# A change to a kernel

A Trainium2 kernel in Tile. Each change is traced through the code before it is run; then its result is given, and at the end why.

## The inputs

From the reference program:

~~~python
D_MODEL = 1024
BATCH = 1
SEQ = 512
DEPTH = 2
DEC_BATCH = 8
DEC_SEQ = 1
PAST_LEN = 4096
PAGE_SIZE = 128
N_MIXERS = 2
N_CHUNK_LAYERS = (DEPTH + N_MIXERS - 1) // N_MIXERS
N_DELTA_LAYERS = DEPTH // N_MIXERS
CHUNK = 128
D_A = 2 * D_MODEL
H_A = 8
HD_A = D_A // H_A
H_B = 8
DK = 128
DV = 128
KEY_DIM = H_B * DK
VAL_DIM = H_B * DV
QKV_DIM = 2 * KEY_DIM + VAL_DIM
B_IN_DIM = QKV_DIM + VAL_DIM + 2 * H_B
CONV_W = 4
DELTA_CHUNK = 64
D_FF = ((8 * D_MODEL + 3 * 256 - 1) // (3 * 256)) * 256
EPS = 1e-6
kernel_name = "hybrid_chunkmlp_gdn_decode_step"
_drawn_inputs = setup_inputs
def setup_inputs(seed: int = 0) -> dict:
    key = jax.random.key(seed)
    ks = jax.random.split(key, 24)
    f32 = jnp.float32
    NA, NB = N_CHUNK_LAYERS, N_DELTA_LAYERS
    def nrm(k, shape, scale):
        return jax.random.normal(k, shape, f32) * scale
    def gain(k, shape):
        return 1.0 + 0.05 * jax.random.normal(k, shape, f32)
    dt = jnp.exp(jax.random.uniform(ks[16], (NB, H_B), f32, math.log(1e-3), math.log(1e-1)))
    return {
        'x_prompt': nrm(ks[0], (BATCH, SEQ, D_MODEL), 1.0),
        'x_sample': nrm(ks[1], (DEC_BATCH, DEC_SEQ, D_MODEL), 1.0),
        'state_delta': nrm(ks[2], (NB, DEC_BATCH, H_B, DK, DV), 0.1),
        'state_conv': nrm(ks[3], (NB, DEC_BATCH, CONV_W - 1, QKV_DIM), 1.0),
        'norm_mix': gain(ks[4], (DEPTH, D_MODEL)),
        'norm_ffn': gain(ks[5], (DEPTH, D_MODEL)),
        'norm_final': gain(ks[6], (D_MODEL,)),
        'a_w_in': nrm(ks[7], (NA, D_MODEL, 2 * D_A), D_MODEL ** -0.5),
        'a_v_norm': gain(ks[8], (NA, D_A)),
        'a_w_spatial': nrm(ks[9], (NA, H_A, CHUNK, CHUNK), 0.5 * CHUNK ** -0.5),
        'a_b_spatial': 1.0 + 0.1 * jax.random.normal(ks[10], (NA, H_A, CHUNK), f32),
        'a_w_out': nrm(ks[11], (NA, D_A, D_MODEL), 0.5 * D_A ** -0.5),
        'b_w_in': nrm(ks[12], (NB, D_MODEL, B_IN_DIM), D_MODEL ** -0.5),
        'b_w_conv': nrm(ks[13], (NB, CONV_W, QKV_DIM), CONV_W ** -0.5),
        'b_a_log': jnp.log(jax.random.uniform(ks[14], (NB, H_B), f32, 1.0, 16.0)),
        'b_dt_bias': dt + jnp.log(-jnp.expm1(-dt)),
        'b_o_norm': gain(ks[15], (NB, DV)),
        'b_w_out': nrm(ks[17], (NB, VAL_DIM, D_MODEL), 0.5 * VAL_DIM ** -0.5),
        'ffn_w_in': nrm(ks[18], (DEPTH, D_MODEL, 2 * D_FF), D_MODEL ** -0.5),
        'ffn_w_out': nrm(ks[19], (DEPTH, D_FF, D_MODEL), 0.5 * D_FF ** -0.5),
    }
def setup_inputs(seed=0):
    import zlib
    import numpy as np
    out = dict(_drawn_inputs(seed))
    spreads = {}
    factors = {'b_o_norm': 3.707}
    for name, (base, spread) in spreads.items():
        noise = np.random.default_rng([zlib.crc32(name.encode()), seed]).standard_normal(out[name].shape)
        drawn = base * np.exp(spread * noise) if base else spread * noise
        out[name] = __import__('jax').numpy.asarray(drawn.astype(out[name].dtype))
    for name, factor in factors.items():
        out[name] = (out[name] * factor).astype(out[name].dtype)
    return out
~~~

## The kernel

This version passes the check below. Parts that the changes do not touch are left out, as marked.

~~~python
from contextlib import ExitStack
import concourse.bass as bass
import concourse.tile as tile
from concourse import mybir
from concourse.masks import make_identity
from concourse._compat import with_exitstack
F32 = mybir.dt.float32
F32R = mybir.dt.float32r
I32 = mybir.dt.int32
AF = mybir.ActivationFunctionType
ALU = mybir.AluOpType
PSUM = bass.MemoryType.PSUM
P = 128
D = 1024
KD = D // P
DA = 2048
DFF = 2816
NF = DFF // P
H = 8
C = 128
NCH = 4
T = 512
NS = 8
TT = T + NS
QKV = 3072
GATE0 = 3072
BA0 = 4096
EPS = 1e-6
EARLY = 2
BIG = 1e30
HALF = ((0, 256), (256, 264))
PARTS = (((0, P), (P, P)), ((0, P), (P, P), (2 * P, NS)))
# ... lines 33 to 40 left out
):
    nc = tc.nc
    cst = ctx.enter_context(tc.tile_pool(name="cst", bufs=1))
    big = ctx.enter_context(tc.tile_pool(name="big", bufs=1))
    wraw = ctx.enter_context(tc.tile_pool(name="wraw", bufs=4))
    wspl = ctx.enter_context(tc.tile_pool(name="wspl", bufs=4))
    t1p = ctx.enter_context(tc.tile_pool(name="t1p", bufs=6))
    t2p = ctx.enter_context(tc.tile_pool(name="t2p", bufs=6))
    sm = ctx.enter_context(tc.tile_pool(name="sm", bufs=2))
    sc = ctx.enter_context(tc.tile_pool(name="sc", bufs=3))
    mmp = ctx.enter_context(tc.tile_pool(name="mmp", bufs=3, space=PSUM))
    axp = ctx.enter_context(tc.tile_pool(name="axp", bufs=3, space=PSUM))
    sxp = ctx.enter_context(tc.tile_pool(name="sxp", bufs=2, space=PSUM))
    uid = [0]
    def nm(s):
        uid[0] += 1
        return f"{s}{uid[0]}"
    def region(i, shape, name, dt=F32):
        return big.tile(shape, dt, tag=f"R{i}", name=nm(name))
    def regions(i, name, dt=F32):
        return big.tile([P, 2, 8 * TT], dt, tag=f"D{i}", name=nm(name))
    def part(t, i, n):
        return t[:, i, :n * P].rearrange("p (a b) -> p a b", a=n)
    def t1(shape=(P, 264)):
        return t1p.tile(list(shape), F32, tag="t1", name=nm("t1_"))
    def t2(shape=(P, 528)):
        return t2p.tile(list(shape), F32, tag="t2", name=nm("t2_"))
    def small(shape, name):
        return sm.tile(list(shape), F32, tag=name, name=nm(name))
    def mmps():
        return mmp.tile([P, 512], F32, tag="mm", name=nm("mm"))
    def axps():
        return axp.tile([P, 512], F32, tag="ax", name=nm("ax"))
    def sxps():
        return sxp.tile([P, 512], F32, tag="sx", name=nm("sx"))
    def sc2():
        return sc.tile([P, 4, P], F32, tag="sc2", name=nm("sc2_"))
    V, S, G, PE = nc.vector, nc.scalar, nc.gpsimd, nc.tensor
    ones = cst.tile([P, P], F32, name="ones")
    G.memset(ones, 1.0)
    mhalf = cst.tile([P, 1], F32, name="mhalf")
    G.memset(mhalf, -0.5)
    warm = cst.tile([P, 1], F32, name="warm")
    S.activation(warm, ones[:, 0:1], AF.Gelu_apprx_tanh)
    ident = cst.tile([P, P], F32, name="ident")
    make_identity(nc, ident)
    def const_load(ap, shape, name):
        t = cst.tile(list(shape), F32, name=name)
        nc.sync.dma_start(t, ap)
        return t
    def rsqrt(s, n, p=P):
        if n <= 4:
            y = sm.tile([P, 4], F32, tag="rs_p", name=nm("rs_p"), bufs=4)[:p, :n]
            G.tensor_tensor(y, s, mhalf[:p].to_broadcast((p, n)), ALU.pow)
            return y
        if n <= 32:
            y = sm.tile([P, 32], F32, tag="rs_y", name=nm("rs_y"), bufs=4)[:p, :n]
            u = sm.tile([P, 32], F32, tag="rs_u", name=nm("rs_u"))[:p, :n]
        else:
            y, u = t1()[:p, :n], t1()[:p, :n]
        yi = y.bitcast(I32)
        V.tensor_scalar(yi, s.bitcast(I32), 1, None, ALU.logical_shift_right)
        V.tensor_scalar(yi, yi, -1, 0x5F1FFFF9, ALU.mult, ALU.add)
        V.scalar_tensor_tensor(u, y, -0.375 * 0.703952253, y, ALU.mult, ALU.mult)
        V.tensor_tensor(u, u, s, ALU.mult)
        V.scalar_tensor_tensor(y, u, 0.375 * 0.703952253 * 2.38924456, y, ALU.add, ALU.mult)
        V.scalar_tensor_tensor(u, y, 64.0 / 9.0, y, ALU.mult, ALU.mult)
        V.tensor_tensor(u, u, s, ALU.mult)
        V.scalar_tensor_tensor(u, u, -10.0 / 3.0, u, ALU.add, ALU.mult)
        V.scalar_tensor_tensor(y, u, 5.0, y, ALU.add, ALU.mult)
        return y
    def load_raw(src, nk, parts=1):
        raw = wraw.tile([P, 8, P], F32, tag="raw", name=nm("raw"))
        n = nk // parts
        for i in range(0, nk, n):
            nc.sync.dma_start(raw[:, i:i + n, :], src[:, i:i + n, :])
        return raw
    def split_w(raw, nk, eng=None, parts=1):
        w = wspl.tile([P, 2, 8, P], F32R, tag="wsp", name=nm("wsp"))
        n = nk // parts
        for i in range(0, nk, n):
            r, hi = raw[:, i:i + n, :], w[:, 0, i:i + n, :]
            S.copy(hi, r)
            (eng or V).tensor_tensor(w[:, 1, i:i + n, :], r, hi.bitcast(F32), ALU.subtract)
        return w
    def weights(src, nk=KD, eng=None):
        return split_w(load_raw(src, nk), nk, eng)
    steps = {}
    done = [0]
    wide = [True]
    def after(n, step):
        steps.setdefault(done[0] + n, []).append(step)
    def mm3(w, nk, act, h, add=True):
        ps = products(w, nk, act, h, add)
        done[0] += 1
        for step in steps.pop(done[0], ()):
            step()
        return ps
    def pin(ins):
        tc.keep_in_program_order(ins)
    def products(w, nk, act, h, add):
        c0, n = HALF[h]
        ps = mmps()
# ... lines 144 to 156 left out
        return ps
    def split_act(tmp, act, k, c0, n, eng=None):
        hi = act[:, 0, k, c0:c0 + n]
        S.copy(hi, tmp)
        (eng or G).tensor_tensor(act[:, 1, k, c0:c0 + n], tmp, hi.bitcast(F32), ALU.subtract)
    class Norm:
        def __init__(self):
            self.acc = sm.tile([P, TT], F32, tag="sqacc", name=nm("sqacc"), bufs=1)
            self.r = None
            self.rest = {}
        def add(self, x, k, h, eng=None, split=False):
            c0, n = HALF[h]
            a = self.acc[:, c0:c0 + n]
            if k == 0:
                S.activation(a, x[:, k, c0:c0 + n], AF.Square)
            else:
                t = t1()[:, :n]
                S.activation(t, x[:, k, c0:c0 + n], AF.Square)
                if split and k == KD - 1:
                    self.rest[h] = t
                    return
                (eng or V).tensor_tensor(a, a, t, ALU.add)
# ... lines 179 to 192 left out
        def finish(self, h, at=1):
            c0, n = HALF[h]
            dg = []
            def reduce():
                r = self.factors(h)
                for i, (o, w) in enumerate(PARTS[h]):
                    dg.append(t1()[:w, :w])
                    V.tensor_scalar(dg[i], ident[:w, :w], r[:w, i:i + 1], None, ALU.mult)
            def spread():
                rb = axps()
                for i, (o, w) in enumerate(PARTS[h]):
                    pin(
                        PE.matmul(rb[:, o:o + w], lhsT=ones[:w, :], rhs=dg[i], start=True, stop=True))
                if self.r is None:
                    self.r = sm.tile([P, TT], F32, tag="rbc", name=nm("rbc"), bufs=1)
                S.copy(self.r[:, c0:c0 + n], rb[:, :n])
            after(at, reduce)
            after(at + 1, spread)
        def scaled(self, ps, h):
            c0, n = HALF[h]
            t = t1()[:, :n]
            V.tensor_tensor(t, ps[:, :n], self.r[:, c0:c0 + n], ALU.mult)
            return t
    class Feed:
        def __init__(self, x, gain, region, name, after=None):
            self.x, self.gain, self.region, self.name, self.after = x, gain, region, name, after
            self.act = self.norm = None
        def __call__(self, k, h, eng=None):
            self.split(k, h)
            self.square(k, h, eng)
        def split(self, k, h):
            if self.act is None:
                self.act = act_pair(self.region, self.name)
                self.norm = Norm()
            c0, n = HALF[h]
            xs = self.x[:, k, c0:c0 + n]
            hi = self.act[:, 0, k, c0:c0 + n]
            gk = self.gain[:, k:k + 1]
            S.activation(hi, xs, AF.Copy, scale=gk)
            V.scalar_tensor_tensor(self.act[:, 1, k, c0:c0 + n], xs, gk, hi.bitcast(F32), ALU.mult, ALU.subtract)
            if self.after:
                self.after(k, h)
        def square(self, k, h, eng=None, at=1):
            self.norm.add(self.x, k, h, V if k >= 6 else eng)
            if k == KD - 1:
                self.norm.finish(h, at)
    def act_pair(i, name):
        return regions(i, name, F32R).rearrange("p a (k t) -> p a k t", k=8)
    def out_proj(w_out, k0, nk, act, x, xin=None, then=None, early=((), ()), halves=(0, 1), tail=2):
        ws, first = dict(early[0]), dict(early[1])
        order = [(j, h) for h in range(2) for j in ws] + [(n, h) for n in range(len(ws), 8 - tail) for h in range(2)]
        for j, h in order + [(j, h) for h in halves for j in range(8 - tail, 8)]:
            if j not in ws:
                ws[j] = weights(w_out[j][:, k0:k0 + nk, :], nk)
            c0, w = HALF[h]
            ps = mm3(ws[j], nk, act, h, False) if h or j not in first else first[j]
            dst = x[:, j, c0:c0 + w]
            V.tensor_tensor(dst, ps[:, :w], (xin(j)[:, c0:c0 + w] if xin else dst), ALU.add)
            if wide[0] and not h:
                V.tensor_tensor(dst, ps[:, w:], dst, ALU.add)
            if then:
                then(j, h)
    ps = mmps()
    for i in range(14):
        PE.matmul(ps[:, :P], lhsT=ones, rhs=ones, start=True, stop=True)
    x = region(0, [P, KD, TT], "x")
    gmix = const_load(g_mix, (P, 2, KD), "gmix")
    raw0 = []
    for h in range(2):
        c0, n = HALF[h]
        for q in range(0, KD, 2):
            nc.sync.dma_start(x[:, q:q + 2, c0:c0 + n], x_in[:, q:q + 2, c0:c0 + n])
            if (h, q) in ((0, 0), (0, 6)):
                raw0.append(load_raw(a_w_in[16 + len(raw0)], KD, 2 if q == 0 else 1))
    gv = const_load(a_gv, (P, 16), "gv")
    w00 = const_load(a_w00.partition_broadcast(P), (P, 16), "w00")
# ... lines 269 to 271 left out
    feed = Feed(x, gmix[:, 0], 1, "hn")
    w0 = []
    for h in range(2):
        for k in range(KD):
            if k in (1, 7) and not h:
                w0.append(split_w(raw0[len(w0)], KD, V, 2 if k == 1 else 1))
            feed.split(k, h)
    hn, norm = feed.act, feed.norm
    misc = region(7, [P, 4160], "misc")
    wsT = misc[:, 0:1024].rearrange("p (g t) -> p g t", g=8)
    bb = misc[:, 1024:2048].rearrange("p (g t) -> p g t", g=8)
    wsm = misc[:, 2048:3072].rearrange("p (g t) -> p g t", g=8)
    nc.sync.dma_start(wsm, a_wsT)
    nc.sync.dma_start(bb, a_b.partition_broadcast(P))
    G.affine_select(wsT, wsm, [[0, 8], [1, C]], ALU.is_ge, 0.0, base=0, channel_multiplier=-1)
    vtm56 = regions(5, "vtm")
    vtm = [vtm56[:, i, :2 * DA].rearrange("p (c d) -> p c d", c=2) for i in range(2)]
    vs = misc[:, 3072:3200].rearrange("p (n b) -> p n b", n=16)
    ssv = small([P, 8, NCH], "ssv")
    def transposed(u, vf):
        for j in range(2):
            G.tensor_copy(vs[:, 2 * u + j, :], vf[j][:, T:TT])
        for c in range(NCH):
            ps = axps()
            for j in range(2):
                PE.transpose(ps[:, j * P:(j + 1) * P], vf[j][:, c * C:(c + 1) * C], ident)
            dst = vtm[c // 2][:, c % 2, u * 256:(u + 1) * 256]
            V.tensor_copy(dst, ps[:, :256])
            S.activation(t1()[:, :256], ps[:, :256], AF.Square, accum_out=ssv[:, u, c:c + 1])
    for u in range(8):
        ws = [weights(a_w_in[16 + 2 * u + j], eng=V) if u else w0[j] for j in range(2)]
        vf = [t2(), t2()]
        order = ((0, 0), (1, 0), (0, 1), (1, 1))
        for j, h in order:
            c0, nn = HALF[h]
            ps = mm3(ws[j], KD, hn, h)
            if u > 1:
                S.activation(vf[j][:, c0:c0 + nn], norm.scaled(ps, h), AF.Gelu_apprx_tanh)
            else:
                V.tensor_copy(vf[j][:, c0:c0 + nn], ps[:, :nn])
        if not u:
            for h in range(2):
                for k in range(KD):
                    feed.square(k, h, V, 1 + 2 * h)
            vf0 = vf
            continue
        if u == 1:
            for v in (vf0, vf):
                for j, h in order:
                    c0, nn = HALF[h]
                    f = v[j][:, c0:c0 + nn]
                    V.tensor_tensor(f, f, norm.r[:, c0:c0 + nn], ALU.mult)
                    S.activation(f, f, AF.Gelu_apprx_tanh)
            transposed(0, vf0)
        transposed(u, vf)
    sv = small([P, NCH], "sv")
    V.tensor_reduce(sv, ssv.rearrange("p u c -> p c u"), mybir.AxisListType.X, ALU.add)
    V.tensor_scalar(sv, sv, 1.0 / DA, EPS, ALU.mult, ALU.add)
    rv = rsqrt(sv, NCH)
    for c in range(NCH):
        v_c = vtm[c // 2][:, c % 2, :]
        if c % 2:
            S.activation(v_c, v_c, AF.Copy, scale=rv[:, c:c + 1])
        else:
            V.tensor_scalar(v_c, v_c, rv[:, c:c + 1], None, ALU.mult)
    sq16 = t1()[:, :128].rearrange("p (n b) -> p n b", n=16)
    G.tensor_tensor(sq16, vs, vs, ALU.mult)
    svs = small([P, NS], "svs")
    V.tensor_reduce(svs, sq16.rearrange("p n b -> p b n"), mybir.AxisListType.X, ALU.add)
    ps = axps()
    PE.matmul(ps[:, :NS], lhsT=ones, rhs=svs, start=True, stop=True)
    V.tensor_scalar(svs, ps[:, :NS], 1.0 / DA, EPS, ALU.mult, ALU.add)
    rvs = rsqrt(svs, NS)
    G.tensor_tensor(vs, vs, rvs[:, None, :].to_broadcast((P, 16, NS)), ALU.mult)
    G.tensor_tensor(vs, vs, gv[:, :, None].to_broadcast((P, 16, NS)), ALU.mult)
    nc.sync.dma_start(chunk_v, vs)
    mixs = misc[:, 3200:3328].rearrange("p (n b) -> p n b", n=16)
    G.tensor_tensor(mixs, vs, w00[:, :, None].to_broadcast((P, 16, NS)), ALU.mult)
    G.tensor_tensor(mixs, mixs, b00[:, :, None].to_broadcast((P, 16, NS)), ALU.add)
    feed = Feed(x, gffn[:, 0], 1, "hf")
    for half in range(2):
        mid = act_pair(3, "mid")
        ws = {}
        for k, h in [(k, h) for k in range(6) for h in range(2)] + [(6, 0), (7, 0), (6, 1), (7, 1)]:
            if True:
                if k not in ws:
                    ws[k] = weights(a_w_in[half * 8 + k])
                n = half * 8 + k
                c0, nn = HALF[h]
                ps = mm3(ws[k], KD, hn, h)
                ug = norm.scaled(ps, h)
                S.activation(ug, ug, AF.Gelu_apprx_tanh)
                px = axps()
                for i in range(2):
                    PE.matmul(px[:, i * C:(i + 1) * C], lhsT=vtm[h][:, i, n * P:(n + 1) * P], rhs=wsT[:, n // 2, :], start=True, stop=True)
                m = t1()
                V.scalar_tensor_tensor(
                    m[:, :256].rearrange("p (c t) -> p c t", c=2), px[:, :256].rearrange("p (c t) -> p c t", c=2),
                    gv[:, n:n + 1], bb[:, n // 2, None, :].to_broadcast((P, 2, C)), ALU.mult, ALU.add)
                if h:
                    G.tensor_copy(m[:, 256:264], mixs[:, n, :])
                V.tensor_tensor(m[:, :nn], m[:, :nn], ug, ALU.mult)
                split_act(m[:, :nn], mid, k, c0, nn)
        out_proj(a_w_out, half * 8, 8, mid, x, then=feed if half else None)
    def ffn(layer, x, feed, then):
        w_in, w_out = f_w_in[layer], f_w_out[layer]
        hf, norm = feed.act, feed.norm
        for c0f, nk in ((0, 8), (8, 8), (16, 6)):
            mid = act_pair(3, "fm")
            for k in range(nk):
                wg = weights(w_in[c0f + k])
                sg = []
                for h in range(2):
# ... lines 385 to 397 left out
    def spill(k, h):
        if h:
            nc.sync.dma_start(x_d[:, k, :], x[:, k, :])
# ... lines 401 to 417 left out
    cs = cst.tile([P, 24, NS], F32, name="cs")
# ... lines 419 to 435 left out
    def stream(n):
        i = order.index(n)
        for j in order[i:i + 2]:
            if j not in ready:
                ready[j] = weights(b_w_in[j], eng=V)
        return ready[n]
    bas = t2()
    for h in range(2):
        c0, nn = HALF[h]
        ps = mm3(wba, KD, hb, h)
        V.tensor_tensor(bas[:16, c0:c0 + nn], ps[:16, :nn], norm.r[:16, c0:c0 + nn], ALU.mult)
    cum = t1()[:, :C]
    G.affine_select(cum, ones, [[1, C]], ALU.is_ge, 0.0, base=0, channel_multiplier=-1)
    ba = small([P, 16, 5], "ba")
    G.memset(ba, 0.0)
    ps = axps()
    for c in range(NCH):
        PE.transpose(ps[:, c * 16:(c + 1) * 16], bas[:16, c * C:(c + 1) * C], ident[:16, :16])
    V.tensor_copy(ba[:, :, 0:4], ps[:, 0:64].rearrange("p (c e) -> p e c", c=4))
    ps = axps()
    PE.transpose(ps[:NS, 0:16], bas[:16, T:TT], ident[:16, :16])
    V.tensor_copy(ba[:NS, :, 4], ps[:NS, 0:16])
    ax = small([P, H, 5], "ax")
    V.tensor_tensor(ax, ba[:, 8:16, :], dtb[:, :, None].to_broadcast((P, H, 5)), ALU.add)
    sp = small([P, H, 5], "sp")
    V.scalar_tensor_tensor(sp, ax, -1.0, ax, ALU.mult, ALU.max)
    beta = cst.tile([P, H, 5], F32, name="beta")
    ea = small([P, H], "ea")
    S.activation(ea, alog, AF.Exp)
    S.activation(sp, sp, AF.Exp, scale=-1.0)
    S.activation(beta, ba[:, 0:8, :], AF.Exp, scale=-1.0)
    S.activation(sp, sp, AF.Ln, bias=1.0)
    V.tensor_scalar(beta, beta, 1.0, None, ALU.add)
    lnb = small([P, H, 5], "lnb")
    S.activation(lnb, beta, AF.Ln)
    V.reciprocal(beta, beta)
    V.tensor_scalar(lnb, lnb, -1.0, -BIG, ALU.mult, ALU.max)
    V.scalar_tensor_tensor(sp, ax, 0.0, sp, ALU.max, ALU.add)
    g = cst.tile([P, H, 5], F32, name="g")
    V.scalar_tensor_tensor(g, sp, -1.0, ea[:, :, None].to_broadcast((P, H, 5)), ALU.mult, ALU.mult)
    ps = axps()
    PE.matmul(ps[:, 0:32], lhsT=cum, rhs=g[:, :, 0:4], start=True, stop=True)
    PE.matmul(ps[:, 32:64], lhsT=ones, rhs=g[:, :, 0:4], start=True, stop=True)
    rows = cst.tile([P, 3, 32], F32, name="rows")
    gc = rows[:, 0]
    V.tensor_copy(gc, ps[:, 0:32])
    gcb = cst.tile([P, 32], F32, name="gcb")
    V.tensor_tensor(gcb.rearrange("p (h c) -> p h c", c=4), gc.rearrange("p (h c) -> p h c", c=4), lnb[:, :, 0:4], ALU.add)
    ngc = cst.tile([P, 32], F32, name="ngc")
    V.tensor_scalar(ngc, gc, -1.0, None, ALU.mult)
    egl = cst.tile([P, H, NCH], F32, name="egl")
    S.activation(egl.rearrange("p h c -> p (h c)"), ps[:, 32:64], AF.Exp)
    kdec = cst.tile([P, 32], F32, name="kdec")
    V.tensor_tensor(kdec, ps[:, 32:64], gc, ALU.subtract)
    S.activation(kdec, kdec, AF.Exp)
    S.activation(rows[:, 1], gc, AF.Exp)
    V.scalar_tensor_tensor(rows[:, 2].rearrange("p (h c) -> p h c", c=4), rows[:, 1].rearrange("p (h c) -> p h c", c=4), -1.0, beta[:, :, 0:4], ALU.mult, ALU.mult)
    ps = axps()
    PE.transpose(ps[:96, :C], rows.rearrange("p a b -> p (a b)"), ident)
    rsb = t1()
    S.copy(rsb[:96, :C], ps[:96, :C])
    nc.sync.dma_start(rows_d, rsb[:96, :C])
    rows_v = rows_d.rearrange("(a h c) t -> a h c t", a=3, c=NCH)
    smp = small([NS, 3, H], "smp")
    S.activation(smp[:, 0], g[:NS, :, 4], AF.Exp)
    V.tensor_copy(smp[:, 1], beta[:NS, :, 4])
    V.tensor_tensor(smp[:, 2], smp[:, 0], smp[:, 1], ALU.mult)
    nc.sync.dma_start(smp_d, smp)
    smb = cst.tile([P, NS, 3, H], F32, name="smb")
    nc.sync.dma_start(smb, smp_d.partition_broadcast(P))
    egb = smb[:, :, 0]
    def decay(t, hd, keep, sign, base):
        t4 = t[:, 4 * hd:4 * hd + 4]
        nc.sync.dma_start(t4, rows_v[0, hd].partition_broadcast(P))
        G.affine_select(t4, t4, [[0, 4], [-sign, C]], keep, sign * BIG, base=0, channel_multiplier=sign)
    def decay_exp(t, q0, sign, bias):
        for q in range(q0, q0 + 16):
            S.activation(t[:, q], t[:, q], AF.Exp, bias=bias[:, q:q + 1], scale=sign)
    L = region(7, [P, 32, P], "L")
    def row_bcast(kind, hd):
        t = t2((P, NCH, C))
        nc.sync.dma_start(t, rows_v[kind, hd].partition_broadcast(P))
        return t
    def conv_tile(w, n, dst, y=None):
        raw = t2()
        V.memset(raw[:, 0:3], 0.0)
        for h in range(2):
            c0, nn = HALF[h]
            ps = mm3(w, KD, hb, h)
            V.tensor_tensor(raw[:, 3 + c0:3 + c0 + nn], ps[:, :nn], norm.r[:, c0:c0 + nn], ALU.mult)
        nc.sync.dma_start(cv_new[:, n, :], raw[:, 512:523])
        y = y if y is not None else t2()[:, :TT]
        S.activation(y[:, :T], raw[:, 0:T], AF.Copy, scale=wc[:, n, 0:1])
        S.copy(y[:, T:TT], cs[:, n, :])
        for j, m in ((1, T), (2, T), (3, TT)):
            V.scalar_tensor_tensor(y[:, :m], raw[:, j:j + m], wc[:, n, j:j + 1], y[:, :m], ALU.mult, ALU.add)
        S.activation(dst if dst is not None else y, y, AF.Silu)
        return y
    r56 = regions(5, "r56")
    r5, r6 = r56[:, 0], r56[:, 1]
    knT = r5[:, 0:4096].rearrange("p (h t) -> p h t", h=H)
    vsf = r5[:, 4096:4160].rearrange("p (h b) -> p h b", h=H)
    kt = r6[:, 0:4096].rearrange("p (q d) -> p q d", q=32)
    gts = r6[:, 4096:4160].rearrange("p (h b) -> p h b", h=H)
    def gate_tile(hd):
        w = stream(24 + hd)
        gt = t2()
        for h in range(2):
            c0, nn = HALF[h]
            S.activation(gt[:, c0:c0 + nn], norm.scaled(mm3(w, KD, hb, h), h), AF.Silu)
        G.tensor_copy(gts[:, hd, :], gt[:, T:TT])
        nc.sync.dma_start(gate_d[:, hd, :], gt[:, :TT])
    def lanes(ps):
        return ps.rearrange("p (c t) -> p c t", c=4)
    kqs = cst.tile([P, 2, H, NS], F32, name="kqs")
    r34 = regions(3, "r34")
    kcs = r34[:, 0].rearrange("p (h t) -> p h t", h=H)
    kns = region(0, [P, H, NCH, C], "kns")
    def key_tile(hd):
        q0 = hd * 4
        kc = conv_tile(stream(8 + hd), 8 + hd, None, kcs[:, hd, :])
        G.tensor_copy(kqs[:, 0, hd, :], kc[:, T:TT])
        kn = kns[:, hd]
        def normalise():
            pk = axps()
            ssk = small([P, NCH], "ssk")
            for c in range(NCH):
                pin(PE.transpose(pk[:, c * C:(c + 1) * C], kc[:, c * C:(c + 1) * C], ident))
            jk = t1()
            for c in range(NCH):
                S.activation(jk[:, :C], pk[:, c * C:(c + 1) * C], AF.Square, accum_out=ssk[:, c:c + 1])
            V.tensor_scalar(ssk, ssk, EPS, None, ALU.add)
            rk = rsqrt(ssk, 4)
            V.tensor_tensor(kn, lanes(pk), rk[:, :, None].to_broadcast((P, NCH, C)), ALU.mult)
        def back():
            ps = axps()
            for c in range(NCH):
                pin(PE.transpose(ps[:, c * C:(c + 1) * C], kn[:, c], ident))
            S.copy(knT[:, hd, :], ps)
            for c in range(NCH):
                S.activation(kt[:, q0 + c], kn[:, c], AF.Copy, scale=kdec[:, q0 + c:q0 + c + 1])
            if hd >= 6:
                lower(hd)
        after(2, normalise)
        after(4 if hd < 7 else 3, back)
    def lower(hd):
        q0 = hd * 4
        ps = axps()
        for c in range(NCH):
            kk = knT[:, hd, c * C:(c + 1) * C]
            PE.matmul(ps[:, c * C:(c + 1) * C], lhsT=kk, rhs=kk, start=True, stop=True)
        V.tensor_tensor(L[:, q0:q0 + 4], lanes(ps), L[:, q0:q0 + 4], ALU.mult)
    for hd in range(H):
        key_tile(hd)
        if hd < 4:
            decay(L, 2 * hd, ALU.is_gt, 1, 0)
            decay(L, 2 * hd + 1, ALU.is_gt, 1, 0)
        if hd in (2, 4):
            decay_exp(L, 8 * hd - 16, -1.0, gcb)
        if hd >= 5:
            lower(2 * (hd - 5))
            lower(2 * (hd - 5) + 1)
    gate_tile(0)
    gate_tile(1)
    inv = region(0, [P, 4160], "inv")
    W = inv[:, 0:1024].rearrange("p (a b) -> p a b", a=32)
    X = inv[:, 1024:2048].rearrange("p (a b) -> p a b", a=32)
    Xc = inv[:, 2048:3072].rearrange("p (a b) -> p a b", a=32)
    Zc = inv[:, 3072:4096].rearrange("p (a b) -> p a b", a=32)
    Lv = L.rearrange("p q j -> p j q")
    for b in range(4):
        o = 32 * b
        V.transpose(W[o:o + 32], Lv[o:o + 32, o:o + 32, :])
    G.memset(X, 0.0)
    G.memset(inv[:, 1024:2048:33], 1.0)
    tmp = sc2().rearrange("p a b -> p (a b)")
    for j in range(31):
        n, m = 31 - j, j + 1
        tm = tmp[:, 256 * (j % 2):256 * (j % 2) + n * m].rearrange("p (a b) -> p a b", a=n)
        V.tensor_tensor(tm, W[:, j, j + 1:32, None].to_broadcast((P, n, m)), X[:, j, None, 0:m].to_broadcast((P, n, m)), ALU.mult)
        V.tensor_tensor(X[:, j + 1:32, 0:m], X[:, j + 1:32, 0:m], tm, ALU.subtract)
    V.transpose(Xc, X.rearrange("p i c -> p c i"))
    V.transpose(Zc, X)
    Xb, Zb = part(r34, 0, 32), part(r34, 1, 32)
    for hd in range(H):
        G.memset(Zb[:, 4 * hd:4 * hd + 4], 0.0)
        G.memset(Xb[:, 4 * hd:4 * hd + 4], 0.0)
    for b in range(4):
        o = 32 * b
        S.copy(Xb[o:o + 32, :, o:o + 32], Xc[o:o + 32].rearrange("p c q -> p q c"))
        V.tensor_copy(Zb[o:o + 32, :, o:o + 32], Zc[o:o + 32].rearrange("p c q -> p q c"))
    for hd in range(2, 5):
        gate_tile(hd)
    q_f = region(0, [P, H, TT], "q")
    def query_conv(hd):
        qc = q_f[:, hd, :]
        conv_tile(stream(hd), hd, qc)
        G.tensor_copy(kqs[:, 1, hd, :], qc[:, T:TT])
    def merge(hd):
        bank = axps if hd % 2 else sxps
        Lq, Xq, Zq = (t[:, hd * 4:hd * 4 + 4] for t in (L, Xb, Zb))
        qab = sc2().rearrange("p a b -> p (a b)")
        qa = qab[:, :256].rearrange("p (a q j) -> p a q j", a=2, q=4)
        G.memset(qa, 0.0)
        pq = bank()[:, 0:128].rearrange("p (q j) -> p q j", q=4)
        for a in range(2):
            o, e = 64 * a, 64 * a + 32
            for c in range(NCH):
                PE.matmul(pq[o:e, c], lhsT=Lq[:, c, o:e], rhs=Zq[:, c, e:e + 32], start=True, stop=True)
            V.tensor_copy(qa[o:e, a], pq[o:e])
        ps = bank()
        pz = ps[:, 0:128].rearrange("p (q j) -> p q j", q=4)
        px = ps[:, 128:256].rearrange("p (q j) -> p q j", q=4)
        for a in range(2):
            o, e = 64 * a, 64 * a + 32
            for c in range(NCH):
                PE.matmul(pz[o:e, c], lhsT=Xq[:, c, o:e], rhs=qa[:, a, c], start=True, stop=True)
                PE.matmul(px[o:e, c], lhsT=qa[:, a, c], rhs=Xq[:, c, o:e], start=True, stop=True)
        for a in range(2):
            o, e = 64 * a, 64 * a + 32
            zz = Zq[o:e, :, e:e + 32]
            V.tensor_tensor(zz, zz, pz[o:e], ALU.subtract)
            xx = Xq[e:e + 32, :, o:e]
            V.tensor_tensor(xx, xx, px[o:e], ALU.subtract)
        ps = bank()
        pv = ps[:64, 0:256].rearrange("p (q j) -> p q j", q=4)
        zr = Zq[:, :, 64:128]
        for c in range(NCH):
            PE.matmul(pv[:, c], lhsT=Lq[:, c, 0:64], rhs=zr[:, c], start=True, stop=True)
        qb = qab[:, 256:].rearrange("p (q j) -> p q j", q=4)
        G.memset(qb[64:128], 0.0)
        S.copy(qb[0:64], pv)
        ps = bank()
        pv = ps[:64, 0:256].rearrange("p (q j) -> p q j", q=4)
        for c in range(NCH):
            PE.matmul(pv[:, c], lhsT=Xq[:, c, 0:64], rhs=qb[:, c], start=True, stop=True)
        V.tensor_tensor(zr[0:64], zr[0:64], pv, ALU.subtract)
    AT = L
    for hd in range(H):
        merge(hd)
        decay(AT, hd, ALU.is_ge, -1, 0)
        if hd % 2:
            query_conv(hd // 2)
    bv = r34[:, 0, :32 * P].rearrange("p (c h d) -> p c h d", c=NCH, h=H)
    for gr in range(2):
        decay_exp(AT, 16 * gr, 1.0, ngc)
    def query_post(hd):
        qc = q_f[:, hd, :]
        ps = axps()
        for c in range(NCH):
            PE.transpose(ps[:, c * C:(c + 1) * C], qc[:, c * C:(c + 1) * C], ident)
        for c in range(NCH):
            cc = slice(c * C, (c + 1) * C)
            S.activation(ps[:, cc], ps[:, cc], AF.Square, accum_out=ssq[:, hd, c:c + 1])
        ps = axps()
        for c in range(NCH):
            cc = slice(c * C, (c + 1) * C)
            PE.matmul(ps[:, cc], lhsT=knT[:, hd, cc], rhs=qc[:, cc], start=True, stop=True)
        a4 = AT[:, hd * 4:hd * 4 + 4, :]
        V.tensor_tensor(a4, lanes(ps), a4, ALU.mult)
        er = row_bcast(1, hd).rearrange("p c t -> p (c t)")
        V.tensor_tensor(qc[:, :T], qc[:, :T], er, ALU.mult)
    def value_tile(hd):
        vc = conv_tile(stream(16 + hd), 16 + hd, None)
        G.tensor_copy(vsf[:, hd, :], vc[:, T:TT])
        ps = axps()
        for c in range(NCH):
            PE.transpose(ps[:, c * C:(c + 1) * C], vc[:, c * C:(c + 1) * C], ident)
        V.tensor_tensor(bv[:, :, hd, :], lanes(ps), beta[:, hd, 0:4, None].to_broadcast((P, NCH, P)), ALU.mult)
    ssq = cst.tile([P, H, NCH], F32, name="ssq")
    rqs = cst.tile([P, H, NCH], F32, name="rqs")
    rq2 = cst.tile([P, H, NCH], F32, name="rq2")
    Sd = cst.tile([P, H, P], F32, name="Sd")
    def q_scale(gr):
        hs = slice(4 * gr, 4 * gr + 4)
        s16 = ssq[:, hs].rearrange("p h c -> p (h c)")
        r16 = rqs[:, hs].rearrange("p h c -> p (h c)")
        V.tensor_scalar(s16, s16, EPS, None, ALU.add)
        V.tensor_scalar(r16, rsqrt(s16, 16), float(P) ** -0.5, None, ALU.mult)
        V.tensor_tensor(rq2[:, hs], rqs[:, hs], rqs[:, hs], ALU.mult)
    def scan_step(gr, c):
        cc = slice(c * C, (c + 1) * C)
        hs = slice(4 * gr, 4 * gr + 4)
        heads = list(enumerate(range(4 * gr, 4 * gr + 4)))
        o_c = bv[:, c, hs, :]
        rhs, S4 = o_c, Sd[:, hs, :]
        po = None
        if c:
            ps = sxps()
            for i, hd in heads:
                PE.matmul(ps[:, i * P:(i + 1) * P], lhsT=knT[:, hd, cc], rhs=Sd[:, hd, :], start=True, stop=True)
            rhs = sc2()
            for i, hd in heads:
                V.scalar_tensor_tensor(rhs[:, i], ps[:, i * P:(i + 1) * P], rows[:, 2, hd * 4 + c:hd * 4 + c + 1], o_c[:, i], ALU.mult, ALU.add)
            po = sxps()
            for i, hd in heads:
                PE.matmul(po[:, i * P:(i + 1) * P], lhsT=q_f[:, hd, cc], rhs=Sd[:, hd, :], start=(i == 0), stop=False, skip_group_check=True)
            for i, hd in heads:
                S.activation(Sd[:, hd], Sd[:, hd], AF.Copy, scale=egl[:, hd, c:c + 1])
        ps = sxps()
        for i, hd in heads:
            PE.matmul(ps[:, i * P:(i + 1) * P], lhsT=Zb[:, hd * 4 + c, :], rhs=rhs[:, i, :], start=True, stop=True)
        vn = sc2()
        S.copy(vn, lanes(ps))
        ps = sxps()
        for i, hd in heads:
            PE.matmul(ps[:, i * P:(i + 1) * P], lhsT=kt[:, hd * 4 + c, :], rhs=vn[:, i, :], start=True, stop=True)
        if c:
            V.tensor_tensor(S4, S4, lanes(ps), ALU.add)
        else:
            V.tensor_copy(S4, lanes(ps))
        po = po or sxps()
        for i, hd in heads:
            PE.matmul(po[:, i * P:(i + 1) * P], lhsT=AT[:, hd * 4 + c, :], rhs=vn[:, i, :], start=not c, stop=True, skip_group_check=True)
        so = small([P, 4], "so")
        jk = sc2()
        for i in range(4):
            S.activation(jk[:, i], po[:, i * P:(i + 1) * P], AF.Square, accum_out=so[:, i:i + 1])
        V.tensor_tensor(so, so, rq2[:, hs, c], ALU.mult)
        V.tensor_scalar(so, so, 1.0 / P, EPS, ALU.mult, ALU.add)
        ro = rsqrt(so, 4)
        V.tensor_tensor(ro, ro, rqs[:, hs, c], ALU.mult)
        V.tensor_tensor(o_c, lanes(po), ro[:, :, None].to_broadcast((P, 4, P)), ALU.mult)
    def sample_norm(gr):
        hs = slice(4 * gr, 4 * gr + 4)
        kq = kqs[:, :, hs, :]
        sq = t1()[:, :64]
        V.tensor_tensor(sq.rearrange("p (a h b) -> p a h b", a=2, h=4), kq, kq, ALU.mult)
        ps = axps()
        PE.matmul(ps[:, :64], lhsT=ones, rhs=sq, start=True, stop=True)
        skq = small([P, 64], "skq")
        V.tensor_scalar(skq, ps[:, :64], EPS, None, ALU.add)
        r = rsqrt(skq, 64).rearrange("p (a h b) -> p a h b", a=2, h=4)
        V.tensor_tensor(kqs[:, 0, hs], kqs[:, 0, hs], r[:, 0], ALU.mult)
        V.scalar_tensor_tensor(kqs[:, 1, hs], kqs[:, 1, hs], float(P) ** -0.5, r[:, 1], ALU.mult, ALU.mult)
    pkq = cst.tile([P, H, NS, 2], F32, name="pkq")
    states = []
    def sample_load():
        hd, i = divmod(len(states), 2)
        st = t2()[:, :512].rearrange("p (b v) -> p b v", b=4)
        nc.sync.dma_start(st, st_delta[4 * i:4 * i + 4, hd].rearrange("b k v -> k b v"))
        states.append(st)
    def sample_step():
        hd, i = divmod(len(states) - 1, 2)
        ps = axps()
        for b in range(4):
            pin(PE.matmul(ps[:, 2 * b:2 * b + 2], lhsT=states[-1][:, b, :], rhs=kqs[:, :, hd, 4 * i + b], start=True, stop=True))
        V.tensor_copy(pkq[:, hd, 4 * i:4 * i + 4], ps[:, :8].rearrange("p (b a) -> p b a", a=2))
        if len(states) < 2 * H:
            sample_load()
    def sample_finish(gr):
        hs = slice(4 * gr, 4 * gr + 4)
        ef, bf, ebf = (smb[:, :, a, hs].rearrange("p b h -> p h b") for a in range(3))
        pk, pq = pkq[:, hs, :, 0], pkq[:, hs, :, 1]
        def cell():
            return t1()[:, :32].rearrange("p (h b) -> p h b", h=4)
        def total(t):
            ps = axps()
            PE.matmul(ps[:, :32], lhsT=ones, rhs=t.rearrange("p h b -> p (h b)"), start=True, stop=True)
            return ps[:, :32].rearrange("p (h b) -> p h b", h=4)
# ... lines 796 to 804 left out
        ps = axps()
# ... lines 806 to 812 left out
        ro = rsqrt(so, 32).rearrange("p (h b) -> p h b", h=4)
        V.scalar_tensor_tensor(pk, pk, go, ro, ALU.mult, ALU.mult)
    for hd in range(4):
        query_post(hd)
# ... lines 817 to 830 left out
    for hd in range(4, 8):
        value_tile(hd)
    q_scale(1)
    def o_post(h):
        c0 = HALF[h][0]
        for p in range(4):
            pair = slice(2 * p, 2 * p + 2)
            gt = t2()[:, :512].rearrange("p (h t) -> p h t", h=2)
            nc.sync.dma_start(gt, gate_d[:, pair, c0:c0 + 256])
            pt = axps()
            for j in range(2):
                for i in range(2):
                    o = (2 * j + i) * C
                    PE.transpose(pt[:, o:o + C], bv[:, 2 * h + i, 2 * p + j, :], ident)
            V.scalar_tensor_tensor(gt, pt.rearrange("p (h t) -> p h t", h=2), go, gt, ALU.mult, ALU.mult)
            hi = ob[:, 0, pair, c0:c0 + 256]
            S.copy(hi, gt)
            V.tensor_tensor(ob[:, 1, pair, c0:c0 + 256], gt, hi.bitcast(F32), ALU.subtract)
    scan_step(1, 0)
    gate_tile(5)
# ... lines 851 to 856 left out
    o_post(0)
    wo = [(j, weights(b_w_out[j])) for j in range(EARLY)]
    scan_step(1, 2)
    first = [(j, mm3(w, KD, ob, 0)) for j, w in wo]
    scan_step(1, 3)
    nc.sync.dma_start(nd_prompt, Sd)
    o_post(1)
    hi = ob[:, 0, :, T:TT]
    S.copy(hi, gts)
    V.tensor_tensor(ob[:, 1, :, T:TT], gts, hi.bitcast(F32), ALU.subtract)
    x = region(0, [P, KD, TT], "x2")
    xt = {}
    def xin(n):
        if n not in xt:
            xt[n] = t2()
            nc.sync.dma_start(xt[n][:, :TT], x_d[:, n, :])
        return xt[n]
    feed = Feed(x, gffn[:, 1], 5, "hf")
    out_proj(b_w_out, 0, 8, ob, x, xin=xin, then=feed, early=(wo, first))
    wide[0] = True
    fin, xg = Norm(), []
    def last(k, h):
        if not xg:
            xg.append(region(7, [P, KD, TT], "xg"))
        c0, n = HALF[h]
        fin.add(x, k, h, V, split=True)
        S.activation(xg[0][:, k, c0:c0 + n], x[:, k, c0:c0 + n], AF.Copy, scale=gfin[:, k:k + 1])
        if k < KD - 1:
            return
        if h:
            def store():
                r = fin.r[:, None, c0:c0 + n]
                for k0, k1, eng in ((0, 2, V), (2, 5, G), (5, 8, G)):
                    y = xg[0][:, k0:k1, c0:c0 + n]
                    eng.tensor_tensor(y, y, r.to_broadcast((P, k1 - k0, n)), ALU.mult)
                    nc.sync.dma_start(y_b[:, k0:k1, :], y)
            fin.finish(h)
            after(2, store)
        else:
            pts = []
            for half in range(2):
                for i in range(2):
                    pt = (mmps, sxps)[half]()
                    for k2 in range(4):
                        pin(PE.transpose(pt[:, k2 * P:(k2 + 1) * P], xg[0][:, 4 * half + k2, i * P:(i + 1) * P], ident))
                    pts.append((half, i, pt))
                if not half:
                    r = fin.factors(h)
            for half, i, pt in pts:
                yt = t2()[:, :512]
                if i:
                    S.activation(yt, pt, AF.Copy, scale=r[:, i:i + 1])
                else:
                    V.tensor_scalar(yt, pt, r[:, i:i + 1], None, ALU.mult)
                (nc.scalar if i else nc.sync).dma_start(y_a[i * P:(i + 1) * P, 512 * half:512 * half + 512], yt)
    def new_states(hd, i, n):
        bs = slice(4 * i, 4 * i + 4)
        t = []
        def load():
            st, db = sc2(), sc2()
            nc.sync.dma_start(st, st_delta[bs, hd].rearrange("b k v -> k b v"))
            nc.sync.dma_start(db, dl_d[hd, bs].partition_broadcast(P))
            t.extend((st, db))
        def update():
            st, db = t
            pin(G.tensor_tensor(st, st, egb[:, bs, hd:hd + 1].to_broadcast((P, 4, P)), ALU.mult))
            for b in range(4):
                V.scalar_tensor_tensor(st[:, b], db[:, b], kqs[:, 0, hd, 4 * i + b:4 * i + b + 1], st[:, b], ALU.mult, ALU.add)
            nc.sync.dma_start(nd_sample[bs, hd].rearrange("b k v -> k b v"), st)
        after(n, load)
        after(n + 3, update)
    for hd in range(H):
# ... lines 929 to 931 left out
def kernel(**inputs):
# ... lines 933 to 936 left out
    def cc(a):
        return np.ascontiguousarray(a)
    i = {k: np.asarray(v) for k, v in inputs.items()}
    xa = np.concatenate([i["x_prompt"].reshape(T, D), i["x_sample"].reshape(NS, D)], axis=0)
    def wt(w):
        k, n = w.shape
        return cc(w.reshape(k // P, P, n // P, P).transpose(2, 1, 0, 3))
    arrays = {
# ... lines 945 to 949 left out
        "g_fin": cc(i["norm_final"].reshape(KD, P).T),
        "a_w_in": wt(i["a_w_in"][0]),
        "a_gv": cc(i["a_v_norm"][0].reshape(16, P).T),
        "a_wsT": cc(i["a_w_spatial"][0].transpose(2, 0, 1)),
# ... lines 954 to 977 left out
    args = [nc.dram_tensor(f"in_{k}", a.shape, mybir.dt.from_np(a.dtype), kind="ExternalInput").ap() for k, a in arrays.items()]
    args += [nc.dram_tensor(f"out_{k}", s, F32, kind="ExternalOutput").ap() for k, s in outs.items()]
# ... lines 980 to 997 left out
~~~

## The check

Each version is built for the chip and then run in the instruction-level simulator with its race detector on. The run must end, and the outputs must be finite and agree with the reference within bounds. A version can fail by a data race, a semaphore race, a deadlock, NaN or inf, wrong values, a read of memory that it has not written, or a refusal by the build. The simulator fills memory that was never written with NaN and refuses most reads of bytes that still belong to an earlier tile. Tile gives a tile its slot at its first write; tiles of one tag take their slots in the order in which the code first writes them, while other ready work may be reordered; a deadlock over slots is found when the kernel is built. The race detector takes semaphore waits and drains, with what follows from them, as order. Queue order serves between TensorE's matmuls and transposes, except in the row-tile case below; on another engine it does not order a compute instruction's write after an earlier compute instruction's read, whatever the distance. It also counts as data races, when nothing orders them, two engines on one PSUM bank and 32-partition quadrant, reads included; two matmuls from different row tiles of one tiling mode into one bank and quadrant; and two Pool instructions in which different Q7 cores both read or both write the same 16 partitions, the cores being counted from each operand's start partition. A wait on an engine's compute instruction covers its earlier compute instructions. Most reads of SBUF or PSUM bytes last written under another tensor's name are refused, padding included.

## Change 1, to the kernel above

~~~diff
--- before.py
+++ after.py
@@ -299,7 +299,7 @@
             V.tensor_copy(dst, ps[:, :256])
             S.activation(t1()[:, :256], ps[:, :256], AF.Square, accum_out=ssv[:, u, c:c + 1])
     for u in range(8):
-        ws = [weights(a_w_in[16 + 2 * u + j], eng=V) if u else w0[j] for j in range(2)]
+        ws = nxt if u == 1 else [weights(a_w_in[16 + 2 * u + j]) if u else w0[j] for j in range(2)]
         vf = [t2(), t2()]
         order = ((0, 0), (1, 0), (0, 1), (1, 1))
         for j, h in order:
@@ -310,6 +310,7 @@
             else:
                 V.tensor_copy(vf[j][:, c0:c0 + nn], ps[:, :nn])
         if not u:
+            nxt = [weights(a_w_in[18 + j]) for j in range(2)]
             for h in range(2):
                 for k in range(KD):
                     feed.square(k, h, V, 1 + 2 * h)
@@ -508,6 +509,8 @@
         t4 = t[:, 4 * hd:4 * hd + 4]
         nc.sync.dma_start(t4, rows_v[0, hd].partition_broadcast(P))
         G.affine_select(t4, t4, [[0, 4], [-sign, C]], keep, sign * BIG, base=0, channel_multiplier=sign)
+        if t is L:
+            V.tensor_tensor(t4, t4, gcb[:, 4 * hd:4 * hd + 4, None].to_broadcast((P, 4, C)), ALU.subtract)
     def decay_exp(t, q0, sign, bias):
         for q in range(q0, q0 + 16):
             S.activation(t[:, q], t[:, q], AF.Exp, bias=bias[:, q:q + 1], scale=sign)
@@ -551,29 +554,32 @@
     r34 = regions(3, "r34")
     kcs = r34[:, 0].rearrange("p (h t) -> p h t", h=H)
     kns = region(0, [P, H, NCH, C], "kns")
+    def square_sums(y, bank):
+        sq = t2()[:, :T]
+        S.activation(sq, y[:, :T], AF.Square)
+        ps = bank()
+        for c in range(NCH):
+            pin(PE.matmul(ps[:, c:c + 1], lhsT=sq[:, c * C:(c + 1) * C], rhs=ones[:, 0:1], start=True, stop=True))
+        return ps[:, :NCH]
     def key_tile(hd):
         q0 = hd * 4
         kc = conv_tile(stream(8 + hd), 8 + hd, None, kcs[:, hd, :])
         G.tensor_copy(kqs[:, 0, hd, :], kc[:, T:TT])
         kn = kns[:, hd]
         def normalise():
+            ssk = small([P, NCH], "ssk")
+            V.tensor_scalar(ssk, square_sums(kc, sxps), EPS, None, ALU.add)
+            rk = rsqrt(ssk, 4)
             pk = axps()
-            ssk = small([P, NCH], "ssk")
             for c in range(NCH):
                 pin(PE.transpose(pk[:, c * C:(c + 1) * C], kc[:, c * C:(c + 1) * C], ident))
-            jk = t1()
-            for c in range(NCH):
-                S.activation(jk[:, :C], pk[:, c * C:(c + 1) * C], AF.Square, accum_out=ssk[:, c:c + 1])
-            V.tensor_scalar(ssk, ssk, EPS, None, ALU.add)
-            rk = rsqrt(ssk, 4)
             V.tensor_tensor(kn, lanes(pk), rk[:, :, None].to_broadcast((P, NCH, C)), ALU.mult)
         def back():
             ps = axps()
             for c in range(NCH):
                 pin(PE.transpose(ps[:, c * C:(c + 1) * C], kn[:, c], ident))
             S.copy(knT[:, hd, :], ps)
-            for c in range(NCH):
-                S.activation(kt[:, q0 + c], kn[:, c], AF.Copy, scale=kdec[:, q0 + c:q0 + c + 1])
+            V.tensor_tensor(kt[:, q0:q0 + 4], kn, kdec[:, q0:q0 + 4, None].to_broadcast((P, NCH, C)), ALU.mult)
             if hd >= 6:
                 lower(hd)
         after(2, normalise)
@@ -590,8 +596,9 @@
         if hd < 4:
             decay(L, 2 * hd, ALU.is_gt, 1, 0)
             decay(L, 2 * hd + 1, ALU.is_gt, 1, 0)
-        if hd in (2, 4):
-            decay_exp(L, 8 * hd - 16, -1.0, gcb)
+        if hd == 4:
+            for q in (0, 16):
+                S.activation(L[:, q:q + 16], L[:, q:q + 16], AF.Exp, scale=-1.0)
         if hd >= 5:
             lower(2 * (hd - 5))
             lower(2 * (hd - 5) + 1)
@@ -620,10 +627,11 @@
     for hd in range(H):
         G.memset(Zb[:, 4 * hd:4 * hd + 4], 0.0)
         G.memset(Xb[:, 4 * hd:4 * hd + 4], 0.0)
-    for b in range(4):
-        o = 32 * b
-        S.copy(Xb[o:o + 32, :, o:o + 32], Xc[o:o + 32].rearrange("p c q -> p q c"))
-        V.tensor_copy(Zb[o:o + 32, :, o:o + 32], Zc[o:o + 32].rearrange("p c q -> p q c"))
+    for q in range(0, 32, 8):
+        for b in range(4):
+            o = 32 * b
+            S.copy(Xb[o:o + 32, q:q + 8, o:o + 32], Xc[o:o + 32, :, q:q + 8].rearrange("p c q -> p q c"))
+            V.tensor_copy(Zb[o:o + 32, q:q + 8, o:o + 32], Zc[o:o + 32, :, q:q + 8].rearrange("p c q -> p q c"))
     for hd in range(2, 5):
         gate_tile(hd)
     q_f = region(0, [P, H, TT], "q")
@@ -681,12 +689,7 @@
         decay_exp(AT, 16 * gr, 1.0, ngc)
     def query_post(hd):
         qc = q_f[:, hd, :]
-        ps = axps()
-        for c in range(NCH):
-            PE.transpose(ps[:, c * C:(c + 1) * C], qc[:, c * C:(c + 1) * C], ident)
-        for c in range(NCH):
-            cc = slice(c * C, (c + 1) * C)
-            S.activation(ps[:, cc], ps[:, cc], AF.Square, accum_out=ssq[:, hd, c:c + 1])
+        V.tensor_copy(ssq[:, hd], square_sums(qc, axps))
         ps = axps()
         for c in range(NCH):
             cc = slice(c * C, (c + 1) * C)
@@ -886,10 +889,10 @@
         if h:
             def store():
                 r = fin.r[:, None, c0:c0 + n]
-                for k0, k1, eng in ((0, 2, V), (2, 5, G), (5, 8, G)):
-                    y = xg[0][:, k0:k1, c0:c0 + n]
-                    eng.tensor_tensor(y, y, r.to_broadcast((P, k1 - k0, n)), ALU.mult)
-                    nc.sync.dma_start(y_b[:, k0:k1, :], y)
+                for k0 in range(0, KD, 2):
+                    y = xg[0][:, k0:k0 + 2, c0:c0 + n]
+                    V.tensor_tensor(y, y, r.to_broadcast((P, 2, n)), ALU.mult)
+                    nc.sync.dma_start(y_b[:, k0:k0 + 2, :], y)
             fin.finish(h)
             after(2, store)
         else:
~~~

### Trace

1. The hunks, in the diff's order.
   - Loop over `u`: `ws` for `u == 1` comes from `nxt`, traced at the end of `u == 0`. Tags `raw` and `wsp` (4 buffers each). `eng=V` is dropped.
   - `decay`: for `t is L`, a Vector subtraction of `gcb` from `t4`, shape [128, 4, 128].
   - `square_sums`: a `t2` tile, four matmuls into one bank, columns 0 to 3.
   - `normalise`: sums from `square_sums(kc, sxps)` instead of accumulated squares of `pk`; `back`: one Vector product for `kt`.
   - `hd == 4`: two exponentials over 16 tiles of `L` with no bias.
   - `Xb`/`Zb`: copies cut into groups of 8 tiles.
   - `query_post`: `ssq` from `square_sums(qc, axps)`.
   - `store`: four Vector pairs instead of one Vector and two GpSimd pieces.

2. Does the weight prefetch starve its tags or meet an unset name? At `u = 0` the list uses `w0[0]`, `w0[1]`; the conditional reads `nxt` only at `u = 1`, after its assignment. `wsp` then holds w0 (2) and nxt (2), which is 4 of 4. At `u = 2` two more need w0's slots, whose last readers are the products of `u = 0`, traced earlier. Columns 18 and 19 equal 16 + 2·1 + j. In `split_w`, `(eng or V)` gives Vector anyway. No cycle.

3. Is the new subtraction right for the first use? Before, `decay_exp(L, ..., -1.0, gcb)` computed exp(-row + gcb[q]). Now t4 = row - gcb[q], then `scale=-1.0` gives exp(gcb[q] - row). For hd 0 the slice is 0:4, for hd 3 it is 12:16, for hd 7 it is 28:32, matching q = 4·hd + c. Masked entries hold `sign * BIG` = 1e30; minus gcb they stay 1e30 and the exponential gives 0. `gcb` is written before the first call. Shapes [128, 4, 128] agree, all in SBUF.

4. Is the exponential now before all its subtractions have been traced? `decay(L, 2*hd)` and `2*hd+1` run for hd 0 to 3, so all eight heads are subtracted by hd = 3. The two activations are at hd = 4, tiles 0:16 and 16:32. `lower(0)` and `lower(1)` first run at hd = 5, and `back` calls `lower(hd)` only for hd 6 and 7. The value in `L` is equal to the former.

5. Which other calls meet `if t is L`? After the inverse, the code says `AT = L`. That binds the same Python object, so `t is L` is true also in `decay(AT, hd, ALU.is_ge, -1, 0)` inside the merge loop. The printed code rebinds neither name in between. So all eight heads of `AT` have `gcb` subtracted too.

6. Does something take that second subtraction back? `decay_exp(AT, 16 * gr, 1.0, ngc)` is unchanged and uses bias `ngc` = -gc. Before: exp(gc_t - gc_s), at most 1 for t at or after s, as gc falls. Now: exp(gc_t - gcb_s - gc_s) = exp(gc_t - 2·gc_s - lnb_s). The surplus factor is exp(-gc_s - lnb_s), with gc_s negative and lnb_s = -ln(1 + e^-b), also negative. Both terms raise the exponent. At t = s it is |gc_s| + |lnb_s|. Masked entries are -1e30 and still give 0. The numbers in `AT` are therefore wrong on every schedule.

7. Finite or not? g = -softplus(a + dt_bias)·A. A is uniform in 1 to 16; dt is log-uniform in 0.001 to 0.1; a is close to unit normal, since the input is normalised and `b_w_in` is scaled by D^-0.5. The mean of softplus is about 1.6·dt, so over 128 tokens |gc| reaches about 205·A·dt. For A = 8.5 and dt = 0.01 that is 17; for A = 12 and dt = 0.05 it is 123; for A = 16 and dt = 0.1 over 300. fp32 exp overflows above 88.7, which needs A·dt near 0.43; integrating the draws gives about one head in eight, so roughly two chances in three that one of the 8 heads overflows inside `AT`.

8. What about smaller exponents? `scan_step` multiplies `AT` with `vn` into `po` and takes `AF.Square`, whose fp32 limit is passed once |po| exceeds about 1.8e19, an exponent near 44. That needs A·dt near 0.2, met by about 28 % of heads, so by at least one of 8 in over nine draws of ten. `so` is then inf. Where `AT` itself is inf, its products with `vn` of both signs, summed in the matmul, would give NaN. No clamp lies between `decay_exp` and the matmul in the printed lines.

9. Is `square_sums` right? lhsT is sq[:, 128 tokens], rhs is ones[:, 0:1], so the output [128, 1] holds, per token, the sum over channels: what `accum_out` gave after the transposes. Columns 0 to 3 are all written before the read of `[:, :NCH]`. The Trainium skill's PSUM page says `first_mm` clears bits and not data, so four single matmuls in one bank keep their results. The `t2` and `sx` tiles are released by the matmuls and the following Vector read; no slot is held across steps.

10. Can the query sums see altered `qc`? `square_sums(qc, axps)` is traced before `V.tensor_tensor(qc[:, :T], qc[:, :T], er, ...)`, and Tile tracks the write after the read. `ssq` is assigned before `query_post(0)` is called.

11. `kt`: `kn` is [128, 4, 128], kdec[:, q0:q0+4] is broadcast on the last axis; the product per c equals the former scaled copy. `Xb`/`Zb`: q takes 0, 8, 16, 24; all 32 tiles and four diagonal blocks are covered after the memsets.

12. `store`: k0 takes 0, 2, 4, 6; every piece of `xg` columns 256 to 520 is scaled once and sent, after `spread` has made `fin.r`. Vector replaces GpSimd; the operands are SBUF fp32. That closes.

13. Weighing: steps 2 to 4 and 9 to 12 show no build refusal, race or unwritten read. The certain fault is step 5: the identity test also matches `AT`. Step 8 makes it likely that the growing exponentials overflow in fp32, first in `AT` or in the squares, rather than merely giving finite wrong values. The forecast is a non-finite value, with finite wrong values as the alternative if the drawn decays are mild.

Verdict before the run: it produces NaN or inf (chance of passing: 2 in 100).

### Result

The version produced NaN or inf.

~~~text
NonfiniteError: dt.float32@sx1313_10773_set:[[512, 128], [1, 128]]_acted has 2267 nonfinite elements, 13.836669921875%
~~~

## Trying a fix

Steps 5, 6 and 8: `sx1313` is an `sxps` tile, and its 128 by 128 view fits one head's `po` slice under `AF.Square` in `scan_step`; 2267 of 16384 elements is the printed 13.8367 per cent. The subtraction must be tied to the `L` pass, since `AT` names the same object.

~~~diff
--- before.py
+++ after.py
@@ -510,5 +510,5 @@
         nc.sync.dma_start(t4, rows_v[0, hd].partition_broadcast(P))
         G.affine_select(t4, t4, [[0, 4], [-sign, C]], keep, sign * BIG, base=0, channel_multiplier=sign)
-        if t is L:
+        if sign > 0:
             V.tensor_tensor(t4, t4, gcb[:, 4 * hd:4 * hd + 4, None].to_broadcast((P, 4, C)), ALU.subtract)
     def decay_exp(t, q0, sign, bias):
~~~

Only the calls with sign 1 now subtract `gcb`; the merge loop passes -1, so `decay_exp` with `ngc` again gives exponents of at most about 0, and masked entries still give 0. The first `L` pass is unchanged. No tile, slot or instruction is added. The remaining risk is a fault in `store`, the sums or the sample path that the early stop hid; the printed arithmetic shows none. Chance of passing: 90 in 100.

The patched version passed the check.

The pass confirms that keeping the `gcb` subtraction out of the `AT` calls cures the fault; the patched version was not run on a chip. Nothing of the change is given up: `L` keeps its subtraction and its two wide exponentials, and no order is added. The other hunks passed together with the patch, so none is proven alone. The printed lines show no other identity test to mend.

## Why change 1 failed

The rule is Python's: `AT = L` binds a second name to one object, so an identity test in a shared helper cannot tell the two uses apart; the rest is the code's arithmetic. Before the change `decay` only loaded and masked, and each use got its own bias in `decay_exp`, `gcb` for `L` and `ngc` for `AT`. A chip would compute the same wrong exponents; that is not run.

The trace in hindsight. The trace reached the real cause. Step 5 decided it: "`t is L` is true also in `decay(AT, hd, ALU.is_ge, -1, 0)`". Step 6 gave the surplus factor, and step 8 the likely site, the squares.

The result settles the doubt of steps 7 and 13 over finite or not: nonfinite. The count 2267 is not a multiple of 128, so at least one row is spoilt only in part; the name in the message, an `sx` tile with `_acted` and not the tile of `AT`, speaks for overflow in the squares. The odds in steps 7 and 8 were estimates from the input draws, not from printed values. The scan's first calls lie in left-out lines, but the verdict did not need them. The patched version's pass agrees with steps 3 and 4, which found the first use on `L` right.

To carry over. When a change branches on a buffer's identity inside a shared helper, list every name bound to that object and every call, here `AT = L`. For each call, check that the bias moved out of the exponential is moved only there.
